# A change to a kernel

A Trainium2 kernel in raw Bass. Each change is traced through the code before it is run; then its result is given, and at the end why.

## The inputs

From the reference program:

~~~python
D_MODEL = 2048
BATCH = 1
SEQ = 256
DEPTH = 1
N_META = 16
GRID_W = 64
C_HY = 1024
HY_ORDER = 2
HY_EMB = 33
HY_HID = 64
SHORT_K = 3
C_FN = 1024
FN_GROUPS = 4
C_NA = 1024
NA_HEADS = 16
NA_HEAD_DIM = C_NA // NA_HEADS
NA_KH_MAX = 8
NA_KW = 16
NA_QB = 16
NA_KU = 32
N_BRANCH = 3
EPS = 1e-6
NEG_INF = -1e30
SPLIT_SIZES = ((HY_ORDER + 1) * C_HY, C_HY, C_FN, C_FN, 3 * C_NA, C_NA, N_BRANCH * D_MODEL)
N_IN = sum(SPLIT_SIZES)
kernel_name = 'hybrid_hyena_fnet_natten_encoder'
_drawn_inputs = setup_inputs
def setup_inputs(seed: int = 0) -> dict:
    key = jax.random.key(seed)
    ks = jax.random.split(key, 24)
    def nrm(k, shape, std):
        return std * jax.random.normal(k, shape, jnp.float32)
    L = SEQ + N_META
    decay0 = jnp.linspace(math.log(1e-2) / 1.5, math.log(1e-2) / 0.3, C_HY, dtype=jnp.float32)
    return {
        'x': nrm(ks[0], (BATCH, SEQ, D_MODEL), 1.0),
        'meta_tokens': nrm(ks[1], (N_META, D_MODEL), 1.0),
        'norm_g': 1.0 + nrm(ks[2], (DEPTH, D_MODEL), 0.02),
        'w_in': nrm(ks[3], (DEPTH, D_MODEL, N_IN), D_MODEL ** -0.5),
        'hy_conv_w': nrm(ks[4], (DEPTH, SHORT_K, (HY_ORDER + 1) * C_HY), SHORT_K ** -0.5),
        'hy_conv_b': nrm(ks[5], (DEPTH, (HY_ORDER + 1) * C_HY), 0.02),
        'hy_flt_w1': nrm(ks[6], (DEPTH, HY_EMB, HY_HID), HY_EMB ** -0.5),
        'hy_flt_b1': nrm(ks[7], (DEPTH, HY_HID), 0.1),
        'hy_flt_w2': nrm(ks[8], (DEPTH, HY_HID, HY_HID), HY_HID ** -0.5),
        'hy_flt_b2': nrm(ks[9], (DEPTH, HY_HID), 0.1),
        'hy_flt_w3': nrm(ks[10], (DEPTH, HY_HID, HY_HID), HY_HID ** -0.5),
        'hy_flt_b3': nrm(ks[11], (DEPTH, HY_HID), 0.1),
        'hy_flt_w4': nrm(ks[12], (DEPTH, HY_HID, HY_ORDER * 2 * C_HY), 0.5 * L ** -0.5),
        'hy_flt_freq': 1.0 + nrm(ks[13], (DEPTH, HY_HID), 0.1),
        'hy_decay': jnp.broadcast_to(decay0, (DEPTH, HY_ORDER, 2, C_HY)) + nrm(ks[14], (DEPTH, HY_ORDER, 2, C_HY), 0.1),
        'hy_skip': nrm(ks[15], (DEPTH, HY_ORDER, C_HY), 0.5),
        'na_rpb': nrm(ks[16], (DEPTH, NA_HEADS, 2 * NA_KH_MAX - 1, 2 * NA_KW - 1), 0.1),
        'na_meta_bias': nrm(ks[17], (DEPTH, NA_HEADS, N_META), 0.1),
        'w_branch_a': nrm(ks[18], (DEPTH, C_HY, D_MODEL), C_HY ** -0.5),
        'w_branch_b': nrm(ks[19], (DEPTH, C_FN, D_MODEL), C_FN ** -0.5),
        'w_branch_c': nrm(ks[20], (DEPTH, C_NA, D_MODEL), C_NA ** -0.5),
        'w_out': nrm(ks[21], (DEPTH, D_MODEL, D_MODEL), D_MODEL ** -0.5),
        'final_g': 1.0 + nrm(ks[22], (D_MODEL,), 0.02),
    }
def setup_inputs(seed=0):
    import zlib
    import numpy as np
    out = dict(_drawn_inputs(seed))
    spreads = {}
    factors = {'norm_g': 4.802,
     'hy_conv_b': 3.776,
     'na_rpb': 50.936,
     'na_meta_bias': 173.157,
     'final_g': 22.656}
    for name, (base, spread) in spreads.items():
        noise = np.random.default_rng([zlib.crc32(name.encode()), seed]).standard_normal(out[name].shape)
        drawn = base * np.exp(spread * noise) if base else spread * noise
        out[name] = jnp.asarray(drawn.astype(out[name].dtype))
    for name, factor in factors.items():
        out[name] = (out[name] * factor).astype(out[name].dtype)
    return out
~~~

## The kernel

This version passes the check below. Parts that the changes do not touch are left out, as marked.

~~~python
from contextlib import ExitStack
import math
import numpy as np
import concourse.bass as bass
from concourse import mybir
F32 = mybir.dt.float32
F32R = mybir.dt.float32r
ALU = mybir.AluOpType
ACT = mybir.ActivationFunctionType
D = 2048
L = 272
NM = 16
NG = L - NM
C = 1024
CC = 256
CH = C // CC
# ... lines 17 to 20 left out
HEADS = 16
HC = HEADS // CH
# ... lines 23 to 25 left out
HL = L // 2
TOK = [(NM, 128), (NM + 128, 128), (0, NM)]
BLOCKS = [("u", 0, L), ("q", 6 * C, NG), ("k", 7 * C, L), ("v", 8 * C, L), ("x1", C, L), ("x2", 2 * C, NG + 2),
          ("hgate", 3 * C, NG), ("fin", 4 * C, L), ("ngate", 9 * C, NG), ("fgate", 5 * C, NG)]
# ... lines 30 to 39 left out
STACK = 64 + NM
# ... lines 41 to 57 left out
    before = 2 + c * NBLK + BLOCK_AT[name] + 1
# ... lines 59 to 78 left out
def constants():
# ... lines 80 to 92 left out
    first, extra = slice(NM, NM + 128), slice(0, NM)
    te, to, tr = slice(NM, NM + 128), slice(NM + 128, L), slice(0, NM)
    is_even = 1.0 - FPOS[tr, None] % 2
    filt = two_parts(np.concatenate([cosk[te, first], sink[te, first], cosk[to, first], sink[to, first],
                                     cosk[te, extra], sink[te, extra], cosk[to, extra], sink[to, extra]], axis=1),
                     np.concatenate([cosk[tr, first] * is_even, sink[tr, first] * is_even,
                                     cosk[tr, first] * (1.0 - is_even), sink[tr, first] * (1.0 - is_even),
# ... lines 100 to 108 left out
    cos_rest, sin_rest = np.zeros((NM, NG)), np.zeros((NM, NG))
# ... lines 110 to 129 left out
def build(nc, x, meta, w_stream, filt_in, sym_in, fch_in, ftok_in, net_in, negt_in, mask_in, ident_in, params_in, w4,
          decay, rpb, mbias, final_g, out):
    y_dram = nc.dram_tensor("branch_y", [3, 128, 2 * CH, NG], F32, kind="Internal").ap()
    at = [(nc.sbuf_base + 63) // 64 * 64]
    def place(name, shape, dt=F32):
        t = nc.alloc_sbuf_tensor_at(name, shape, dt, offset=at[0])
        at[0] += (4 * int(np.prod(shape[1:])) + 63) // 64 * 64
        assert at[0] <= nc.sbuf_usable_end, (name, at[0])
        return t
# ... lines 139 to 157 left out
    ftok_hi = place("ftok_hi", [128, 6, NG], F32R)
    ftok_lo = place("ftok_lo", [128, 3, NG], F32R)
    filt_hi = place("filt_hi", [128, 2 * FSTACK - 2 * NM], F32R)
    filt_lo = place("filt_lo", [128, FSTACK], F32R)
    w4_at = at[0]
    w4s = place("w4s", [128, 2, CC])
    at[0] = w4_at
    w4_lo = place("w4_lo", [128, 2, CC], F32R)
    w4_hi = place("w4_hi", [128, 2, CC], F32R)
    absd = place("absd", [128, 2, CC])
    sd_rest = place("sd_rest", [128, 2, CC], F32R)
    kspec = place("kspec", [128, 2, 3, 2, CC])
    uT_hi = place("uT_hi", [128, 3, CC], F32R)
    uT_lo = place("uT_lo", [128, 2, CC], F32R)
    bias_t = place("bias_t", [128, HC, BT])
    rows_t = place("rows_t", [128, HC, RPB_W])
    meta_t = place("meta_t", [128, HC * NM])
# ... lines 175 to 182 stand in the diff
    attn_end = at[0]
    at[0] = attn_at
    sd_hi = place("sd_hi", [128, 2, 2, CC], F32R)
    sd_lo = place("sd_lo", [128, 2, 2, CC], F32R)
    hm = place("hm", [128, 2, CC])
    at[0] = attn_end
    x1 = place("x1", [128, 2, L])
    x2_at = at[0]
    x2 = place("x2", [128, 2, L])
    x2_end = at[0]
    at[0] = x2_at
    sd = place("sd", [128, 2, CC])
    at[0] = x2_end
    o = place("o", [128, 2, NG])
    ystage = place("ystage", [128, 2, NG])
    fold_at = at[0]
# ... lines 199 to 208 left out
    q_two = place("q_two", [128, HC, NG], F32R)
    k_hi = place("k_hi", [128, HC, L + NM], F32R)
    k_lo = place("k_lo", [128, HC, L + NM], F32R)
# ... lines 212 to 216 left out
    gate = place("gate", [128, 2, NG])
# ... lines 218 to 232 left out
    m_hi = place("m_hi", [128, KT, NG], F32R)
    m_lo = place("m_lo", [128, KT, NG], F32R)
    m_end = at[0]
    at[0] = mix_at
    y_raw = place("y_raw", [128, 3, 2 * CH * NG])
    at[0] = m_end
    yb_hi = place("yb_hi", [128, 3, 2 * CH, NG], F32R)
    yb_lo = place("yb_lo", [128, 3, 2 * CH, NG], F32R)
# ... lines 241 to 251 left out
    with ExitStack() as ctx:
        ps = ctx.enter_context(nc.psum_tensor("ps", [128, 8, 512], F32))
        def sem(name):
            return ctx.enter_context(nc.semaphore(name))
# ... lines 256 to 302 left out
        proj_read = sem("proj_read")
        t_mm = sem("t_mm")
        t_hi = sem("t_hi")
        t_lo = sem("t_lo")
        fwd_mm = sem("fwd_mm")
        y_full = sem("y_full")
        yhi_done = sem("yhi_done")
        ylo_done = sem("ylo_done")
        inv_mm = sem("inv_mm")
        fold_done = sem("fold_done")
        unfolded = sem("unfolded")
        s_mm = sem("s_mm")
        smax_done = sem("smax_done")
        exp_done = sem("exp_done")
        p_done = sem("p_done")
        pt_mm = sem("pt_mm")
# ... lines 319 to 324 stand in the diff
        n1_mm = sem("n1_mm")
        n1_hi = sem("n1_hi")
        n1_lo = sem("n1_lo")
        n2_mm = sem("n2_mm")
        ya_done = sem("ya_done")
        yb_done = sem("yb_done")
        yc_done = sem("yc_done")
        y_written = sem("y_written")
        b_landed = sem("b_landed")
        b_ready = sem("b_ready")
        y_landed = [sem(f"y_landed{i}") for i in range(3)]
        bhi_done = sem("bhi_done")
        blo_done = sem("blo_done")
        gate_done = sem("gate_done")
        br_read = sem("br_read")
        msum_done = sem("msum_done")
# ... lines 341 to 376 left out
        def _(pool):
# ... lines 378 to 380 left out
            def load_filter(g):
# ... lines 382 to 384 left out
                for rows in (slice(0, HID), slice(HID, 2 * HID)):
                    pool.dma_start(w4s[rows, :, :].rearrange("p d n -> p (d n)"), w4[g]).then_inc(w4_landed, 16)
                pool.dma_start(absd[:, :, :].rearrange("p d n -> p (d n)"),
                               decay[g].partition_broadcast(128)).then_inc(dec_landed, 16)
            for stacked in (sd_rest[0:STACK, :, :].rearrange("p d n -> p (d n)"), uT_hi[0:STACK, 2, :],
                            vT_rest[0:STACK, :], pT_rest[0:STACK, :]):
                nc.gpsimd.memset(stacked.bitcast(F32), 0.0).then_inc(zeroed, 1)
# ... lines 392 to 399 left out
            load_table("ftok", ftok_in, ftok_hi[:, :, :].rearrange("p a n -> p (a n)"),
                       ftok_lo[:, :, :].rearrange("p a n -> p (a n)"), 6 * NG)
            load_table("sym", sym_in, sym_hi[:, :], sym_lo[:, :], 7 * L)
            pool.wait_ge(mask_landed, 16)
            def load_bias_rows(c):
                for s in range(2):
                    src = bass.AP(rpb.tensor, c * (HC * RPB_R * RPB_C) + ((5 - s) * RPB_C + KW - GRID_W),
                                  [[1, GRID_W], [RPB_R * RPB_C, HC], [1, RPB_W]])
# ... lines 408 to 410 left out
            def make_bias(c):
                pool.wait_ge(b_landed, (c + 1) * 48)
                for hh in range(HC):
                    grid = bias_t[:, hh, NM:NM + 6 * GRID_W].rearrange("p (j k) -> p j k", j=6)
                    flat = rows_t[:, hh, :]
                    toeplitz = bass.AP(flat.tensor, flat.offset, [[flat.ap[0][0], 128], [RPB_C, 6], [1, GRID_W]])
                    msk = mask[:, :].rearrange("p (a k) -> p a k", a=1).broadcast_to([128, 6, GRID_W])
                    nc.gpsimd.tensor_tensor(grid, toeplitz, msk, ALU.add)
                for lo in (0, NM + 6 * GRID_W):
                    last = nc.gpsimd.tensor_copy(bias_t[:, :, lo:lo + NM], meta_t[:, :].rearrange("p (h m) -> p h m", h=HC))
# ... lines 421 to 426 left out
            nc.gpsimd.memset(y_hi[0:STACK, 2, :, :].rearrange("p r n -> p (r n)").bitcast(F32), 0.0).then_inc(zeroed, 1)
# ... lines 428 to 434 left out
            for c in range(LAST):
# ... lines 436 to 439 left out
                store_y(c, 2, yc_done)
                load_filter(2 * c + 3)
                store_y(c + 1, 1, yb_done)
                pool.wait_ge(smax_done, (c + 1) * HC)
# ... lines 444 to 450 left out
            store_y(LAST, 2, yc_done)
# ... lines 452 to 464 left out
        def _(pe):
            mm = nc.tensor.matmul
            def three(out_ap, a_hi, a_lo, b_hi, b_lo, first, last, skip=False):
                mm(out_ap, a_hi, b_hi, start=first, stop=False)
                mm(out_ap, a_hi, b_lo, start=False, stop=False)
                return mm(out_ap, a_lo, b_hi, start=False, stop=last)
            def stacked(out_ap, a, b, first, last):
                return mm(out_ap, a, b, start=first, stop=last)
            def mlp_matmul(layer):
                if layer == 0:
                    pe.wait_ge(first_landed, 16)
                    ins = mm(ps[0:HID, 3, 0:L], mlpw[0:EMB, 0:HID], zt[:, :], start=True, stop=True)
                else:
                    pe.wait_ge(mlp_sin, layer)
                    ins = mm(ps[0:HID, 3, 0:L], mlpw[:, HID * layer:HID * layer + HID], hid[:, :], start=True, stop=True)
# ... lines 480 to 490 left out
            def make_h4(g, tt):
                p, n = TOK[tt]
                bank = 6 + (tt == 1)
                if tt == 0:
# ... lines 495 to 497 left out
                    if g and g % 2 == 0:
                        pe.wait_ge(o_done, g // 2 * HC)
# ... lines 500 to 503 left out
                out_ap = ps[0:n, bank, :]
                mm(out_ap, hid_s[:, p:p + n], w4_hi[:, :, :].rearrange("p d n -> p (d n)"), start=True, stop=False)
                mm(out_ap, hid_s[:, p:p + n], w4_lo[:, :, :].rearrange("p d n -> p (d n)"), start=False,
                   stop=True).then_inc(h4_mm, 1)
            def even_or_odd(g, tt, done):
# ... lines 509 to 514 left out
                for ri in range(2):
                    out_ap = ps[:, bank, CC * ri:CC * ri + CC]
                    col = 256 * tt + 128 * ri
                    three(out_ap, filt_hi[:, col:col + 128], filt_lo[:, col:col + 128], sd_hi[:, tt, ri, :],
                          sd_lo[:, tt, ri, :], True, False)
                    col += FSTACK
                    last = stacked(out_ap, filt_hi[0:STACK, col:col + 128], sd_rest[0:STACK, ri, :], False, True)
# ... lines 522 to 526 left out
            def filter_f(g):
                bank = 7
                pe.wait_ge(kx_evac, g + 1)
                for ri in range(2):
                    out_ap = ps[0:NM, bank, CC * ri:CC * ri + CC]
                    for tt in range(2):
                        col = 512 + 2 * NM * tt + NM * ri
                        three(out_ap, filt_hi[:, col:col + NM], filt_lo[:, col:col + NM], sd_hi[:, tt, ri, :],
                              sd_lo[:, tt, ri, :], tt == 0, False)
                    col = FSTACK + 512 + NM * ri
                    last = stacked(out_ap, filt_hi[0:STACK, col:col + NM], sd_rest[0:STACK, ri, :], False, True)
                last.then_inc(kf_mm, 1)
            def proj_slab(w, bank, half, p0):
                for nt in range(2):
                    pe.wait_ge(lo_done, 2 * w + nt + 1)
                    for k in range(8):
                        cols = slice(128 * k, 128 * k + 128)
                        last = three(ps[:, bank + nt, 0:L - p0], w_hi[:, w % 2, nt, cols], w_lo[:, w % 4, nt, cols],
# ... lines 545 to 547 left out
            def first_slab():
                for nt in range(2):
                    pe.wait_ge(lo_done, nt + 1)
                    for k in range(8):
                        if nt == 0:
                            pe.wait_ge(xt_lo, k + 1)
                        cols = slice(128 * k, 128 * k + 128)
                        last = three(ps[:, nt, 0:L], w_hi[:, 0, nt, cols], w_lo[:, 0, nt, cols], xn_hi[:, k, :], xn_lo[:, k, :],
# ... lines 556 to 558 left out
            def turn(src, bank):
# ... lines 560 to 564 left out
                last.then_inc(t_mm, 1)
            def forward(f, bank):
                fp, fn = TOK[f]
                for ri in range(2):
                    out_ap = ps[0:fn, bank, CC * ri:CC * ri + CC]
                    main, rest = L * ri + fp, (4 + ri) * L + fp
                    three(out_ap, sym_hi[:, main:main + fn], sym_lo[:, main:main + fn], uT_hi[:, ri, :], uT_lo[:, ri, :],
                          True, False)
                    last = stacked(out_ap, sym_hi[0:STACK, rest:rest + fn], uT_hi[0:STACK, 2, :], False, True)
                last.then_inc(fwd_mm, 1)
            def inverse():
                for i in range(2):
                    for ri in range(2):
                        out_ap = ps[:, 4 + i, HL * ri:HL * ri + HL]
                        for f in range(2):
                            back = 2 * L + HL * (2 * f + ri)
                            three(out_ap, y_hi[:, f, ri, 128 * i:128 * i + 128], y_lo[:, f, ri, 128 * i:128 * i + 128],
                                  sym_hi[:, back:back + HL], sym_lo[:, back:back + HL], f == 0, False)
                        back = 6 * L + HL * ri
                        last = stacked(out_ap, y_hi[0:STACK, 2, ri, 128 * i:128 * i + 128], sym_hi[0:STACK, back:back + HL],
                                       False, True)
                last.then_inc(inv_mm, 1)
            def scores(hh):
                for a in range(2):
                    ks = slice(NM, NM + L) if a == 0 else slice(0, L)
                    q_both = q_two[:, hh, 128 * a:128 * a + 128]
                    mm(ps[:, 6 + a, 0:L], q_both, k_hi[:, hh, ks], start=True, stop=False)
                    last = mm(ps[:, 6 + a, 0:L], q_both, k_lo[:, hh, ks], start=False, stop=True)
                last.then_inc(s_mm, 1)
            def turn_p():
                for a in range(2):
                    g0 = 0 if a == 0 else NM
                    m0 = NG if a == 0 else 0
                    for kt in range(2):
                        nc.tensor.transpose(ps[:, 6, NG * kt + 128 * a:NG * kt + 128 * a + 128],
                                            sco[:, a, g0 + 128 * kt:g0 + 128 * kt + 128], ident[:, :])
# ... lines 601 to 612 stand in the diff
                for i in range(2):
                    last = three(ps[0:n, bank, cols], fi_hi[:, i, p:p + n], fi_lo[:, i, p:p + n], fch_hi[:, i, cols],
                                 fch_lo[:, i, cols], i == 0, i == 1)
                last.then_inc(n1_mm, 1)
            def fnet_tokens():
                for i in range(2):
                    out_ap = ps[:, 4, NG * i:NG * i + NG]
                    for ri in range(2):
                        tab = ri * (1 + i)
                        k0 = FK * ri + i
                        three(out_ap, p2_hi[:, ri, k0:k0 + 128], p2_lo[:, ri, k0:k0 + 128], ftok_hi[:, tab, :],
                              ftok_lo[:, tab, :], ri == 0, False)
                        last = stacked(out_ap, p2_hi[0:STACK, 2, k0:k0 + 128], ftok_hi[0:STACK, 3 + tab, :], False, ri == 1)
                last.then_inc(n2_mm, 1)
            def wide_slab(w, pair, a_hi, a_lo, k0, count, p0):
                for kh in range(2):
                    pe.wait_ge(lo_done, 2 * w + kh + 1)
                    for tt in range(2):
                        toks = slice(p0 + 128 * tt, p0 + 128 * tt + 128)
                        for kk in range(2):
                            k = k0 + 2 * kh + kk
                            cols = slice(WB * kk, WB * kk + WB)
                            last = three(ps[:, pair + tt, :], a_hi[:, k, toks], a_lo[:, k, toks], w_hi[:, w % 2, kh, cols],
# ... lines 636 to 664 left out
            for c in range(CH):
                for t in range(S1):
# ... lines 667 to 700 left out
                    if t == 4:
                        pe.wait_ge(t_lo, c * 3 + 1)
# ... lines 703 to 712 left out
                    if t == 8:
                        pe.wait_ge(p_done, c * HC + 1)
# ... lines 715 to 718 left out
                    if t == 9:
                        pe.wait_ge(pt_lo, c * HC + 1)
                        scores(1)
                        pe.wait_ge(t_lo, c * 3 + 2)
                        pe.wait_ge(ylo_done, c * 6 + 3)
                        inverse()
                    if t in (10, 12, 14):
                        hh = (t - 8) // 2
                        pe.wait_ge(pt_lo, c * HC + hh)
                        pe.wait_ge(smax_done, c * HC + hh + 1)
                        attend(hh - 1)
                        pe.wait_ge(p_done, c * HC + hh + 1)
                        turn_p()
                    if t in (11, 13):
                        hh = (t - 7) // 2
                        pe.wait_ge(o_done, c * HC + hh - 1)
                        scores(hh)
# ... lines 736 to 738 left out
                    if t == 12:
                        pe.wait_ge(t_lo, c * 3 + 3)
# ... lines 741 to 745 left out
                    if t == 15:
                        pe.wait_ge(ylo_done, c * 6 + 6)
                        inverse()
                        pe.wait_ge(o_done, c * HC + 3)
# ... lines 750 to 770 left out
            def pair_free(kind):
                former = FORMER.get(kind)
                if former is None:
                    if kind == ("branch", 0, 0):
                        pe.wait_ge(unfolded, 2 * CH)
                    elif kind == ("gate", 0, 1):
                        pe.wait_ge(o_done, CH * HC)
# ... lines 778 to 788 left out
            def turn_merged(j):
                pair = pair_free(("turn", j))
                pe.wait_ge(msum_done, j + 1)
                for k in range(4):
                    for tt in range(2):
                        last = nc.tensor.transpose(ps[:, pair + k // 2, NG * (k % 2) + 128 * tt:NG * (k % 2) + 128 * tt + 128],
# ... lines 795 to 810 left out
            def last_slabs(pair):
                for tt in range(2):
                    toks = slice(128 * tt, 128 * tt + 128)
                    for q in (2, 3):
                        for kh in range(2):
# ... lines 816 to 818 left out
                            for kk in range(2):
                                k = 4 * q + 2 * kh + kk
                                cols = slice(WB * kk, WB * kk + WB)
                                last = three(ps[:, pair + tt, :], m_hi[:, k, toks], m_lo[:, k, toks],
# ... lines 823 to 834 left out
        def _(act):
            A = nc.scalar.activation
            def split(w, part):
# ... lines 838 to 840 left out
                A(w_hi[:, w % 2, part, :], raw[:, w % 4, 1024 * part:1024 * part + 1024], ACT.Copy).then_inc(hi_done, 1)
# ... lines 842 to 844 left out
            def square(t):
# ... lines 846 to 849 left out
                A(ps[0:n, 4:8, :].rearrange("p a n -> p (a n)"), xin[0:n, t, :], ACT.Square,
                  accum_out=stat[0:n, t:t + 1]).then_inc(x_sq, 1)
            def deviation(t, squares_):
                n = TOK[t][1]
                act.wait_ge(x_sq, squares_)
                A(stat[0:n, 8 + t:9 + t], stat[0:n, t:t + 1], ACT.Sqrt, scale=1.0 / D, bias=stat[0:n, 11:12]).then_inc(x_std, 1)
            def sine(layer):
                act.wait_ge(mlp_red, layer + 1)
                A(hid[:, :], red[:, 0, :], ACT.Sin).then_inc(mlp_sin, 1)
            def turned_high(ks):
                for k in ks:
                    act.wait_ge(xt_mm, k + 1)
                    A(xn_hi[:, k, :], ps[:, 4 + k % 4, 0:L], ACT.Copy, scale=params[:, NGC + k:NGC + k + 1]).then_inc(xt_hi, 1)
            act.wait_ge(eps_set, 1)
            A(stat[:, 15:16], stat[:, 11:12], ACT.Sin)
# ... lines 865 to 878 left out
            def weights4(g):
                act.wait_ge(w4_landed, 32 * g + 32)
                A(w4_hi[:, :, :], w4s[:, :, :], ACT.Copy).then_inc(w4hi_done, 1)
                act.wait_ge(dec_landed, 16 * g + 16)
                A(absd[:, :, :], absd[:, :, :], ACT.Abs).then_inc(dec_abs, 1)
# ... lines 884 to 886 left out
            def envelope(g, tt):
# ... lines 888 to 890 left out
                A(envel[0:n, m % 2, :, :], absd[0:n, :, :], ACT.Exp, scale=negt[0:n, tt:tt + 1]).then_inc(env_done, 1)
            def sd_high(g, tt):
                n = TOK[tt][1]
                act.wait_ge(sd_done, 3 * g + tt + 1)
                if tt < 2:
                    ins = A(sd_hi[:, tt, :, :], sd[:, :, :], ACT.Copy)
                else:
                    A(sd_rest[0:n, :, :], sd[0:n, :, :], ACT.Copy)
                    ins = A(sd_rest[32:32 + n, :, :], sd[0:n, :, :], ACT.Copy)
                ins.then_inc(sdhi_done, 1)
            def keep_x(g):
# ... lines 902 to 905 left out
                A(kspec[:, o_, 0, :, :].rearrange("p r n -> p (r n)"), ps[:, 7, :], ACT.Copy).then_inc(kx_evac, 1)
            def keep_f(g):
                act.wait_ge(kf_mm, g + 1)
                A(kspec[0:NM, g % 2, 2, :, :].rearrange("p r n -> p (r n)"), ps[0:NM, 7, :],
                  ACT.Copy).then_inc(kf_evac, 1)
# ... lines 911 to 913 left out
            A(hid_s[0:HID, :], hid[:, :], ACT.Copy).then_inc(hid_hi, 1)
# ... lines 915 to 953 left out
            def evac(c, name, b):
# ... lines 955 to 957 left out
                src16 = ps[:, bank:bank + 2, 0:NG]
                if name in ("u", "x1", "x2"):
# ... lines 960 to 962 left out
                    for i in range(2):
                        ins = A(dst[:, i, p0:L], ps[:, bank + i, 0:L - p0], ACT.Identity,
                                bias=params[:, bass.ds(c * 2 + (CB + t0 + i), 1)],
                                scale=params[:, bass.ds(c * 2 + (CW + 24 + t0 + i), 1)])
                elif name == "q":
                    for hh in range(HC):
                        r = slice(64 * (hh % 2), 64 * (hh % 2) + 64)
                        ins = A(q_two[r, hh, :].rearrange("p (r n) -> p r n", r=4),
                                ps[r, bank + hh // 2, 0:NG].rearrange("p (r n) -> p r n", r=4)[:, :, ::-1], ACT.Copy, scale=0.125)
                elif name == "k":
                    act.wait_ge(yb_done, c + 1)
                    for odd in range(2):
                        for rows in (0, 64):
                            ins = A(k_hi[rows:rows + 64, odd:HC:2, 0:L], ps[64 * odd:64 * odd + 64, bank:bank + 2, 0:L], ACT.Copy)
                    ins.then_inc(khi_done, 1)
                    act.wait_ge(khi_done, c + 1)
                    ins = A(k_hi[:, :, L:L + NM], k_hi[:, :, 0:NM].bitcast(F32), ACT.Copy)
                elif name == "fin":
                    act.wait_ge(fi_done, c + 2)
                    A(fi_hi[:, :, :], fi[:, :, :], ACT.Copy).then_inc(fihi_done, 1)
                    return
                else:
                    done, turns = {"hgate": (yb_done, c + 1), "ngate": (ya_done, c + 1), "fgate": (yc_done, c + 1)}[name]
                    if turns:
                        act.wait_ge(done, turns)
                    if name == "hgate":
                        act.wait_ge(s_mm, c * HC + HC)
                    ins = A(gate[:, :, :], src16, ACT.Tanh, scale=0.5)
                ins.then_inc(a_ev, 1)
            def turned(n_th, done, dst, rest, bank, ready, w=CC, twin=32):
                act.wait_ge(ready, n_th)
# ... lines 994 to 999 stand in the diff
                    act.wait_ge(y_full, c * 6 + (3 * order + f + 1))
                    ins = A(y_hi[0:n, f, :, :], prod[0:n, 2, :, :], ACT.Copy)
                    if f == 2:
                        ins = A(y_hi[32:32 + n, f, :, :], prod[0:n, 2, :, :], ACT.Copy)
                    ins.then_inc(yhi_done, 1)
            def soft(c, hh):
                act.wait_ge(smax_done, c * HC + hh + 1)
                for a in range(2):
                    ins = A(sco[:, a, :], sco[:, a, :], ACT.Exp, bias=stat[:, 2 + a:3 + a], accum_out=stat[:, 4 + a:5 + a])
                ins.then_inc(exp_done, 1)
            def split_branch(b):
                act.wait_ge(y_landed[b], 16)
                A(yb_hi[:, b, :, :].rearrange("p k n -> p (k n)"), y_raw[:, PLACE[b], :], ACT.Copy).then_inc(bhi_done, 1)
            def gated(j, b):
                m = 3 * j + b
                act.wait_ge(half_used, 2 * (W2 + S2 * j + 6 * b + 4))
# ... lines 1016 to 1020 left out
                A(mgate[:, m % 2, :, :], ps[:, pair:pair + 2, :], ACT.Sigmoid).then_inc(gate_done, 1)
            def channels_high(f, second):
                if not second:
                    for r in range(2):
                        half = slice(FK * r, FK * r + FK)
                        act.wait_ge(n1_mm, f * 3 + r + 1)
                        A(p2_hi[:, r, half], ps[:, 4 + r, half], ACT.Copy).then_inc(n1_hi, 1)
                else:
                    act.wait_ge(n1_mm, f * 3 + 3)
                    for row in (0, 32):
                        ins = A(p2_hi[row:row + NM, 2, :], ps[0:NM, 4, 0:2 * FK], ACT.Copy)
# ... lines 1032 to 1040 left out
                if p == 3:
                    act.wait_ge(zeroed, 5)
                    channels_high(0, False)
                    evac(-1, "fgate", 9)
            for c in range(0, CH):
                for t in range(S1):
                    filter_step(c, t, 0)
                    split(slab_of(c, t) + 2, 0)
                    filter_step(c, t, 1)
                    split(slab_of(c, t) + 2, 1)
                    filter_step(c, t, 2)
                    if t == 3:
                        turned(c * 3 + 1, t_hi, uT_hi[:, 0:2, :], uT_hi[:, 2, :], 4, t_mm)
                    if t % 2 and BLOCKS[t // 2][0] != "v" and (c < LAST or t not in (15, 19)):
                        evac(c, BLOCKS[t // 2][0], t // 2)
                    if t == 4:
# ... lines 1057 to 1067 stand in the diff
                        turned(c * 3 + 3, t_hi, uT_hi[:, 0:2, :], uT_hi[:, 2, :], 4, t_mm)
                    if t == 12:
                        spectra(c, (0, 1), 1)
                    if t == 13:
                        spectra(c, (2,), 1)
                    if t == 0 and c == 0:
                        channels_high(0, True)
                    if t in (16, 17) and c < LAST:
                        channels_high(c + 1, t == 17)
                    if c == LAST and t == 18:
                        split_branch(0)
                    if c == LAST and t == 19:
                        gated(0, 0)
            def merged_high(j):
                act.wait_ge(mt_mm, j + 1)
                pair = PAIR["turn", j]
                A(m_hi[:, 4 * j:4 * j + 4, :].rearrange("p k n -> p (k n)"),
                  ps[:, pair:pair + 2, :].rearrange("p a n -> p (a n)"), ACT.Copy).then_inc(mhi_done, 1)
# ... lines 1086 to 1094 left out
            def squares(i, tt):
                act.wait_ge(h_sum, 2 * i + tt + 1)
                A(fjunk[:, tt, WB * i:WB * i + WB], h[:, tt, WB * i:WB * i + WB], ACT.Square,
                  accum_out=fsq[:, tt, i:i + 1]).then_inc(f_sq, 1)
            A(stat[:, 12:13], ident[:, 0:1], ACT.Sqrt)
# ... lines 1100 to 1107 left out
            for tt in range(2):
                squares(JW - 1, tt)
                act.wait_ge(f_var, tt + 1)
                A(stat[:, 8 + tt:9 + tt], stat[:, 4 + tt:5 + tt], ACT.Sqrt).then_inc(f_std, 1)
            act.wait_ge(f_rstd, 2)
            act.wait_ge(hg_done, 2 * JW)
            A(hg[:, 1, D // 2:], hg[:, 1, D // 2:], ACT.Copy, scale=stat[:, 7:8]).then_inc(f1_done, 1)
# ... lines 1115 to 1117 left out
        def _(dve):
            V = nc.vector
            def lo_part(dst, src, hi):
                return V.tensor_tensor(dst, src, hi.bitcast(F32), ALU.subtract)
            def split(w, part):
                dve.wait_ge(hi_done, 2 * w + part + 1)
                lo_part(w_lo[:, w % 4, part, :], raw[:, w % 4, 1024 * part:1024 * part + 1024],
# ... lines 1125 to 1134 left out
            def mlp_layer(layer):
                dve.wait_ge(mlp_mm, layer + 1)
                link(V.tensor_scalar(red[:, 0, :], ps[0:HID, 3, 0:L], mlpw[:, 3 * HID + layer:3 * HID + layer + 1],
                                     mlpw[:, 3 * HID + 3:3 * HID + 4], ALU.add, ALU.mult))
                link(V.tensor_scalar(red[:, 1, :], red[:, 0, :], 1.0 / TWO_PI, MAGIC, ALU.mult, ALU.add))
                link(V.tensor_scalar(red[:, 2, :], red[:, 1, :], -MAGIC, None, ALU.add))
# ... lines 1141 to 1143 left out
                link(V.scalar_tensor_tensor(red[:, 1, :], red[:, 2, :], -c1, red[:, 0, :], ALU.mult, ALU.add))
                link(V.scalar_tensor_tensor(red[:, 3, :], red[:, 2, :], -c2, red[:, 1, :], ALU.mult, ALU.add))
                link(V.scalar_tensor_tensor(red[:, 1, :], red[:, 2, :], -c3, red[:, 3, :], ALU.mult, ALU.add))
# ... lines 1147 to 1157 left out
            def weights4_low(g):
                dve.wait_ge(w4hi_done, g + 1)
                lo_part(w4_lo[:, :, :], w4s[:, :, :], w4_hi[:, :, :]).then_inc(w4lo_done, 1)
# ... lines 1161 to 1169 left out
            for cols in (slice(0, D // 2), slice(D // 2, D)):
# ... lines 1171 to 1182 left out
            lo_part(hid_s[HID:2 * HID, :], hid[:, :], hid_s[0:HID, :]).then_inc(hid_done, 1)
            turned_low(range(12, KT))
            def sum_and_difference(g, tt):
# ... lines 1186 to 1196 left out
                V.tensor_tensor(sd[0:n, 0, :], hm[0:n, 0, :], hm[0:n, 1, :], ALU.add)
                V.tensor_tensor(sd[0:n, 1, :], hm[0:n, 0, :], hm[0:n, 1, :], ALU.subtract).then_inc(sd_done, 1)
            def sd_low(g, tt):
                n, m = TOK[tt][1], 3 * g + tt
                dve.wait_ge(sdhi_done, m + 1)
                if tt < 2:
                    lo_part(sd_lo[:, tt, :, :], sd[:, :, :], sd_hi[:, tt, :, :]).then_inc(sdlo_done, 1)
                else:
                    lo_part(sd_rest[64:64 + n, :, :], sd[0:n, :, :], sd_rest[0:n, :, :]).then_inc(sdlo_done, 1)
            def both_bins(g):
# ... lines 1207 to 1212 left out
                V.tensor_tensor(even, even, odd, ALU.add).then_inc(k_done, 1)
# ... lines 1214 to 1251 left out
            def fold_fin(c, src, b):
# ... lines 1253 to 1257 left out
                V.tensor_tensor(fi[:, :, NM:NM + 128], src[:, :, 1:129], fi[:, :, NM + 128:L], ALU.add)
                link(V.tensor_tensor(fi[:, :, 0:7], src[:, :, 129:136], fi[:, :, 7:14], ALU.add))
                V.tensor_tensor(fi[:, :, NM + 128:L], src[:, :, 1:129], fi[:, :, NM + 128:L], ALU.subtract)
                V.tensor_tensor(fi[:, :, 7:14], src[:, :, 129:136], fi[:, :, 7:14], ALU.subtract).then_inc(fi_done, 1)
            def evac(c, name, b):
                bank = bank_of(c, b)
                src = ps[:, bank:bank + 2, 0:L]
                src16 = ps[:, bank:bank + 2, 0:NG]
# ... lines 1266 to 1273 left out
                if name in ("u", "x1", "x2"):
                    dst = {"u": u, "x1": x1, "x2": x2}[name]
                    t0 = {"u": 0, "x1": 8, "x2": 16}[name]
                    def tap(j, i, to, frm):
                        return V.scalar_tensor_tensor(dst[:, i, to], ps[:, bank + i, frm],
                                                      params[:, bass.ds(c * 2 + (CW + 24 * j + t0 + i), 1)], dst[:, i, to],
                                                      ALU.mult, ALU.add)
                    p0 = L - BLOCKS[b][2]
                    tap(0, 0, slice(p0 + 1, L), slice(0, L - p0 - 1))
                    link(tap(0, 1, slice(p0 + 1, L), slice(0, L - p0 - 1)))
                    tap(2, 0, slice(p0, L - 1), slice(1, L - p0))
                    ins = tap(2, 1, slice(p0, L - 1), slice(1, L - p0))
                elif name == "q":
                    for hh in range(HC):
                        r, other = (slice(64 * ((hh + n) % 2), 64 * ((hh + n) % 2) + 64) for n in range(2))
                        ins = V.scalar_tensor_tensor(q_two[other, hh, :].rearrange("p (r n) -> p r n", r=4),
                                                     ps[r, bank + hh // 2, 0:NG].rearrange("p (r n) -> p r n", r=4)[:, :, ::-1], 0.125,
                                                     q_two[r, hh, :].rearrange("p (r n) -> p r n", r=4).bitcast(F32),
                                                     ALU.mult, ALU.subtract)
                elif name == "k":
                    dve.wait_ge(h4_read, 6 * c + 6)
                    for odd in range(2):
                        r = slice(64 * odd, 64 * odd + 64)
                        for rows in (0, 64):
                            ins = lo_part(k_lo[rows:rows + 64, odd:HC:2, 0:L], ps[r, bank:bank + 2, 0:L],
                                          k_hi[r, odd:HC:2, 0:L])
                    link(ins)
                    ins = V.tensor_copy(k_lo[:, :, L:L + NM], k_lo[:, :, 0:NM].bitcast(F32))
                elif name == "fin":
                    dve.wait_ge(fihi_done, c + 2)
                    ins = lo_part(fi_lo[:, :, :], fi[:, :, :], fi_hi[:, :, :])
                else:
                    ins = V.scalar_tensor_tensor(gate[:, :, :], gate[:, :, :], 1.0, src16, ALU.add, ALU.mult)
                ins.then_inc(proj_read, 1)
            def turned(n_th, hi_ready, done, dst, hi, rest, bank, w=CC, row=64):
                dve.wait_ge(hi_ready, n_th)
                lo_part(dst, ps[:, bank, :].rearrange("p (t n) -> p t n", t=2), hi)
                lo_part(rest[row:row + NM], ps[0:NM, bank + 1, 0:w], rest[0:NM]).then_inc(done, 1)
            def spectra(c, fs, order):
                for f in fs:
# ... lines 1314 to 1324 left out
                    V.tensor_tensor(prod[0:n, 2, 1, :], prod[0:n, 1, 0, :], prod[0:n, 1, 1, :], ALU.add).then_inc(y_full, 1)
                    dve.wait_ge(yhi_done, c * 6 + nth)
                    lo_part(y_lo[0:n, f, :, :] if f < 2 else y_hi[64:64 + n, f, :, :], prod[0:n, 2, :, :],
                            y_hi[0:n, f, :, :]).then_inc(ylo_done, 1)
            def fold(src):
                mirror = src[:, :, ::-1]
                V.tensor_tensor(folded[:, :, NM:NM + 128], src[:, :, 0:128], mirror[:, :, 0:128], ALU.add)
                V.tensor_tensor(folded[:, :, NM + 128:L], src[:, :, 0:128], mirror[:, :, 0:128], ALU.subtract)
                V.tensor_tensor(folded[:, :, 0:NM // 2], src[:, :, 128:HL], mirror[:, :, 128:HL], ALU.add)
                V.tensor_tensor(folded[:, :, NM // 2:NM], src[:, :, 128:HL], mirror[:, :, 128:HL],
                                ALU.subtract).then_inc(fold_done, 1)
            def unfold(c, src, skip, p0):
                for i in range(2):
                    by = params[:, c * 2 + skip + i:c * 2 + skip + i + 1]
                    V.scalar_tensor_tensor(u[:, i, p0:HL], src[:, i, p0:HL], by, ps[:, 4 + i, p0:HL], ALU.mult, ALU.add)
                    ins = V.scalar_tensor_tensor(u[:, i, HL:L][:, ::-1], src[:, i, HL:L][:, ::-1], by, ps[:, 4 + i, 0:HL],
                                                 ALU.mult, ALU.add)
                link(ins)
                V.tensor_tensor(u[:, :, p0:HL], u[:, :, p0:HL], ps[:, 4:6, HL + p0:L], ALU.add)
                V.tensor_tensor(u[:, :, HL:L][:, :, ::-1], u[:, :, HL:L][:, :, ::-1], ps[:, 4:6, HL:L],
                                ALU.subtract).then_inc(unfolded, 1)
                dve.wait_ge(unfolded, 2 * c + (2 if p0 else 1))
            def biased(c, hh):
                if hh == 0:
                    dve.wait_ge(b_ready, c + 1)
                dve.wait_ge(s_mm, c * HC + hh + 1)
                V.memset(stat[:, 11:12], 0.0)
                for a in range(2):
                    b0 = NM + 2 * GRID_W if a == 0 else 0
                    ins = V.tensor_tensor_reduce(sco[:, a, :], ps[:, 6 + a, 0:L], bias_t[:, hh, b0:b0 + L], 1.0, -3.0e38,
                                                 ALU.add, ALU.max, stat[:, 6 + a:7 + a])
                link(ins)
                V.tensor_scalar(stat[:, 2:4], stat[:, 6:8], -1.0, None, ALU.mult).then_inc(smax_done, 1)
            def normalized(c, hh):
                dve.wait_ge(exp_done, c * HC + hh + 1)
                link(V.reciprocal(stat[:, 8:10], stat[:, 4:6]))
# ... lines 1361 to 1371 stand in the diff
                        dve.wait_ge(n1_hi, f * 3 + r + 1)
                        half = slice(FK * r, FK * r + FK)
                        lo_part(p2_lo[:, r, half], ps[:, 4 + r, half], p2_hi[:, r, half]).then_inc(n1_lo, 1)
                else:
                    dve.wait_ge(n1_hi, f * 3 + 3)
                    lo_part(p2_hi[64:64 + NM, 2, :], ps[0:NM, 4, 0:2 * FK], p2_hi[0:NM, 2, :]).then_inc(n1_lo, 1)
            def fourier_gated(f, gate_read):
                dve.wait_ge(n2_mm, f + 1)
                if f:
                    dve.wait_ge(y_written, f * 48)
                dve.wait_ge(proj_read, gate_read)
                V.scalar_tensor_tensor(ystage[:, :, :], ps[:, 4, :].rearrange("p (i n) -> p i n", i=2), 0.5,
                                       gate[:, :, :], ALU.mult, ALU.mult).then_inc(yb_done, 1)
            def split_branch(b):
                dve.wait_ge(bhi_done, b + 1)
                lo_part(yb_lo[:, b, :, :].rearrange("p k n -> p (k n)"), y_raw[:, PLACE[b], :],
# ... lines 1388 to 1400 left out
            for c in range(0, CH):
                for t in range(S1):
# ... lines 1403 to 1406 left out
                    filter_step(c, t, 1)
                    split(slab_of(c, t) + 2, 1)
                    if t == 2:
                        dve.wait_ge(proj_read, blocks_read(c, "u"))
                        if c:
                            dve.wait_ge(t_mm, c * 3)
                        fold(u)
                    filter_step(c, t, 2)
                    if t in (7, 9, 11, 13):
                        normalized(c, (t - 7) // 2)
                    if t == 3:
                        turned(c * 3 + 1, t_hi, t_lo, uT_lo[:, :, :], uT_hi[:, 0:2, :], uT_hi[:, 2, :], 4)
                    if t % 2 and (c < LAST or t not in (15, 19)):
                        evac(c, BLOCKS[t // 2][0], t // 2)
                    if t == 0 and c == 0:
                        channels_low(0, True)
                    if t == 1 and c == 0:
# ... lines 1424 to 1437 stand in the diff
                        link(V.tensor_tensor(x1[:, :, :], x1[:, :, :], u[:, :, :], ALU.mult))
                        dve.wait_ge(t_mm, c * 3 + 1)
                        fold(x1)
                    if t == 11:
                        turned(c * 3 + 3, t_hi, t_lo, uT_lo[:, :, :], uT_hi[:, 0:2, :], uT_hi[:, 2, :], 4)
                    if t == 12:
                        spectra(c, (0, 1), 1)
                    if t == 13:
                        spectra(c, (2,), 1)
                    if t == 15:
                        dve.wait_ge(inv_mm, c * 2 + 2)
                        unfold(c, x1, SK + 8, NM)
                        link(V.tensor_tensor(u[:, :, NM:L], u[:, :, NM:L], x2[:, :, NM:L], ALU.mult))
                        dve.wait_ge(y_written, c * 48 + 16)
                        V.scalar_tensor_tensor(ystage[:, :, :], u[:, :, NM:L], 0.5, gate[:, :, :], ALU.mult, ALU.mult).then_inc(ya_done, 1)
                        attended(c, 3)
                    if t in (16, 17) and c < LAST:
                        channels_low(c + 1, t == 17)
                    if t == 17:
                        dve.wait_ge(y_written, c * 48 + 32)
                        dve.wait_ge(proj_read, blocks_read(c, "ngate"))
                        V.scalar_tensor_tensor(ystage[:, :, :], o[:, :, :], 0.5, gate[:, :, :], ALU.mult, ALU.mult).then_inc(yc_done, 1)
# ... lines 1460 to 1463 left out
            def merged_low(j):
                dve.wait_ge(mhi_done, j + 1)
                pair = PAIR["turn", j]
                lo_part(m_lo[:, 4 * j:4 * j + 4, :].rearrange("p k n -> p (k n)"),
                        ps[:, pair:pair + 2, :].rearrange("p a n -> p (a n)"),
                        m_hi[:, 4 * j:4 * j + 4, :].rearrange("p k n -> p (k n)")).then_inc(mlo_done, 1)
            def weighted(j, b):
# ... lines 1471 to 1480 left out
                else:
                    V.tensor_tensor(mterm[:, :, :], mgate[:, m % 2, :, :], ps[:, pair:pair + 2, :], ALU.mult).then_inc(br_read, 1)
                    dve.wait_ge(br_read, m + 1)
                    ins = V.tensor_tensor(msum[:, :, :], msum[:, :, :], mterm[:, :, :], ALU.add)
# ... lines 1485 to 1497 left out
            def add_block(i, tt):
                cols = slice(WB * i, WB * i + WB)
# ... lines 1500 to 1505 left out
                V.tensor_tensor(h[:, tt, cols], h[:, tt, cols], ps[:, PAIR["out", i] + tt, :], ALU.add).then_inc(h_sum, 1)
# ... lines 1507 to 1518 left out
            def reciprocal_deviation(tt):
                dve.wait_ge(f_sq, 2 * JW - 1 + tt)
                link(V.tensor_reduce(stat[:, tt:tt + 1], fsq[:, tt, :], mybir.AxisListType.X, ALU.add))
                V.tensor_scalar(stat[:, 4 + tt:5 + tt], stat[:, tt:tt + 1], 1.0 / D, EPS, ALU.mult, ALU.add).then_inc(f_var, 1)
# ... lines 1523 to 1532 left out
def slab_stream(w_in, wa, wb, wc, wo):
    def slab(w, k0, c0):
        return w[k0:k0 + 1024, c0:c0 + CC].reshape(8, 128, 2, 128).transpose(1, 2, 0, 3).reshape(128, 8 * CC)
    turned = np.concatenate([np.arange(128), np.arange(CC - 1, 127, -1)])
    by_chunk = (np.arange(CH)[:, None] * CC + turned[None, :]).reshape(-1)
# ... lines 1538 to 1564 left out
def kernel(x, meta_tokens, norm_g, w_in, hy_conv_w, hy_conv_b, hy_flt_w1, hy_flt_b1, hy_flt_w2, hy_flt_b2, hy_flt_w3,
# ... lines 1566 to 1573 left out
    arrays = {
# ... lines 1575 to 1590 left out
        "mbias": host(na_meta_bias)[0].reshape(CH, HC * NM),
# ... lines 1592 to 1596 left out
    out = nc.dram_tensor("out", [NG, D], F32, kind="ExternalOutput").ap()
    build(nc, out=out, **args)
    r = run_bass_kernel_spmd(nc, [arrays], core_ids=[0])
    return r.results[0]["out"].reshape(1, NG, D)
~~~

## The check

Each version is built for the chip and then run in the instruction-level simulator with its race detector on. The run must end, and the outputs must be finite and agree with the reference within bounds. A version can fail by a data race, a semaphore race, a deadlock, NaN or inf, wrong values, a read of memory that it has not written, or a refusal by the build. The simulator fills memory that was never written with NaN and refuses most reads of bytes that still belong to an earlier tile.

## Change 1, to the kernel above

~~~diff
--- before.py
+++ after.py
@@ -175,8 +175,7 @@
     vT_rest = place("vT_rest", [128, CC], F32R)
     pT_rest = place("pT_rest", [128, NG], F32R)
     attn_at = at[0]
-    vT_hi = place("vT_hi", [128, 2, CC], F32R)
-    vT_lo = place("vT_lo", [128, 2, CC], F32R)
+    v_two = place("v_two", [128, 2 * HC, 128], F32R)
     pT_hi = place("pT_hi", [128, 2, NG], F32R)
     pT_lo = place("pT_lo", [128, 2, NG], F32R)
     sco = place("sco", [128, 2, L])
@@ -319,6 +318,7 @@
         pt_hi = sem("pt_hi")
         pt_lo = sem("pt_lo")
         pv_mm = sem("pv_mm")
+        o_half = sem("o_half")
         o_done = sem("o_done")
         fi_done = sem("fi_done")
         fihi_done = sem("fihi_done")
@@ -601,12 +601,13 @@
                     last = nc.tensor.transpose(ps[0:NM, 7, 128 * a:128 * a + 128], sco[:, a, m0:m0 + NM], ident[:, :])
                 last.then_inc(pt_mm, 1)
             def attend(hh):
-                i = hh // 2
-                for t in range(2):
-                    three(ps[:, 7, NG:2 * NG], vT_hi[:, t, 128 * i:128 * i + 128], vT_lo[:, t, 128 * i:128 * i + 128],
-                          pT_hi[:, t, :], pT_lo[:, t, :], t == 0, False)
-                stacked(ps[:, 7, NG:2 * NG], vT_rest[0:STACK, 128 * i:128 * i + 128], pT_rest[0:STACK, :], False,
-                        True).then_inc(pv_mm, 1)
+                out_ap = ps[:, 7, NG:2 * NG]
+                first, second = (v_two[:, HC * t + hh, :] for t in range(2))
+                mm(out_ap, first, pT_hi[:, 0, :], start=True, stop=False)
+                mm(out_ap, first, pT_lo[:, 0, :], start=False, stop=False)
+                mm(ps[0:64, 7, NG:2 * NG], vT_rest[0:STACK, 64 * hh:64 * hh + 64], pT_rest[0:STACK, :], start=False, stop=False)
+                mm(out_ap, second, pT_hi[:, 1, :], start=False, stop=False)
+                mm(out_ap, second, pT_lo[:, 1, :], start=False, stop=True).then_inc(pv_mm, 1)
             def fnet_channels(t, bank):
                 p, n = TOK[t]
                 cols = (slice(0, FK + 1), slice(FK - 1, 2 * FK), slice(0, 2 * FK))[t]
@@ -994,6 +995,21 @@
                 A(dst, ps[:, bank, :].rearrange("p (t n) -> p t n", t=2), ACT.Copy)
                 A(rest[0:NM], ps[0:NM, bank + 1, 0:w], ACT.Copy)
                 A(rest[twin:twin + NM], ps[0:NM, bank + 1, 0:w], ACT.Copy).then_inc(done, 1)
+            def turned_values(c):
+                act.wait_ge(t_mm, c * 3 + 2)
+                A(v_two[:, :, 0:64], ps[:, 4, :].rearrange("p (b n) -> p b n", n=64), ACT.Copy)
+                A(vT_rest[0:NM], ps[0:NM, 5, 0:CC], ACT.Copy)
+                A(vT_rest[32:32 + NM], ps[0:NM, 5, 0:CC], ACT.Copy).then_inc(t_hi, 1)
+            def attended(c, hh):
+                r = slice(64 * (hh % 2), 64 * (hh % 2) + 64)
+                low = slice(64 - 64 * (hh % 2), 128 - 64 * (hh % 2))
+                act.wait_ge(pv_mm, c * HC + hh + 1)
+                if hh < HC - 1:
+                    act.wait_ge(pt_mm, c * HC + hh + 2)
+                if c and hh < 2:
+                    act.wait_ge(yc_done, c)
+                A(o[r, hh // 2, :].rearrange("p (r n) -> p r n", r=4),
+                  ps[low, 7, NG:2 * NG].rearrange("p (r n) -> p r n", r=4)[:, :, ::-1], ACT.Copy).then_inc(o_half, 1)
             def spectra(c, fs, order):
                 for f in fs:
                     n = TOK[f][1]
@@ -1057,11 +1073,16 @@
                         spectra(c, (0, 1), 0)
                     if t == 5:
                         keep_f(2 * c + 1)
+                    if t == 6:
                         spectra(c, (2,), 0)
+                    if t in (10, 12, 14):
+                        attended(c, (t - 10) // 2)
+                    if t == 15:
+                        attended(c, 3)
                     if t in (8, 10, 12, 14):
                         turned(c * HC + (t - 6) // 2, pt_hi, pT_hi[:, :, :], pT_rest, 6, pt_mm, NG, 64)
                     if t == 8:
-                        turned(c * 3 + 2, t_hi, vT_hi[:, :, :], vT_rest, 4, t_mm)
+                        turned_values(c)
                     if t in (7, 9, 11, 13):
                         soft(c, (t - 7) // 2)
                     if t == 11:
@@ -1361,11 +1382,16 @@
                 for a in range(2):
                     ins = V.tensor_scalar(sco[:, a, :], sco[:, a, :], stat[:, 8 + a:9 + a], None, ALU.mult)
                 ins.then_inc(p_done, 1)
+            def turned_values(c):
+                dve.wait_ge(t_hi, c * 3 + 2)
+                lo_part(v_two[:, :, 64:128], ps[:, 4, :].rearrange("p (b n) -> p b n", n=64), v_two[:, :, 0:64])
+                lo_part(vT_rest[64:64 + NM], ps[0:NM, 5, 0:CC], vT_rest[0:NM]).then_inc(t_lo, 1)
             def attended(c, hh):
                 r = slice(64 * (hh % 2), 64 * (hh % 2) + 64)
-                dve.wait_ge(pv_mm, c * HC + hh + 1)
-                V.tensor_copy(o[r, hh // 2, :].rearrange("p (r n) -> p r n", r=4),
-                              ps[r, 7, NG:2 * NG].rearrange("p (r n) -> p r n", r=4)[:, :, ::-1]).then_inc(o_done, 1)
+                dve.wait_ge(o_half, c * HC + hh + 1)
+                rows = o[r, hh // 2, :].rearrange("p (r n) -> p r n", r=4)
+                V.tensor_tensor(rows, rows, ps[r, 7, NG:2 * NG].rearrange("p (r n) -> p r n", r=4)[:, :, ::-1],
+                                ALU.add).then_inc(o_done, 1)
             def channels_low(f, second):
                 if not second:
                     for r in range(2):
@@ -1424,14 +1450,14 @@
                         fourier_gated(0, 2)
                     if t == 4:
                         spectra(c, (0, 1), 0)
-                    if t == 5:
+                    if t == 6:
                         spectra(c, (2,), 0)
                     if t in (8, 10, 12, 14):
                         turned(c * HC + (t - 6) // 2, pt_hi, pt_lo, pT_lo[:, :, :], pT_hi[:, :, :], pT_rest, 6, NG, 32)
                     if t in (10, 12, 14):
                         attended(c, (t - 10) // 2)
                     if t == 8:
-                        turned(c * 3 + 2, t_hi, t_lo, vT_lo[:, :, :], vT_hi[:, :, :], vT_rest, 4)
+                        turned_values(c)
                     if t == 9:
                         dve.wait_ge(inv_mm, c * 2 + 1)
                         unfold(c, u, SK, 0)
~~~

### Trace

1. The diff, in order.
   - `vT_hi` and `vT_lo` become one tile, `v_two [128, 8, 128]`.
   - A semaphore `o_half` is added.
   - `attend` is rewritten as five matmuls into bank 7, columns 256:512. One of them writes only partitions 0:64.
   - ACT gains `turned_values` (banks 4 and 5 to `v_two` and `vT_rest`) and `attended` (bank 7 to `o`).
   - ACT runs `spectra(c, (2,), 0)` at t=6 instead of t=5, `attended` at t=10, 12, 14 and 15, and `turned_values` at t=8.
   - DVE gains `turned_values`. Its `attended` becomes an add gated by `o_half`, and its `spectra(2)` moves to t=6.

2. Space. The old pair took 2·(2·256·4) = 4096 bytes and `v_two` takes 8·128·4 = 4096. Every later address is unchanged. The overlay `sd_hi` (2·2·256·4 = 4096) covers exactly `v_two`, as it covered the pair.

3. Does the interleaved layout break the overlay order? DVE now writes low parts across all of the `sd_hi` bytes, not only the upper half. Its write waits on `t_hi` at c*3+2, which follows `t_mm` at c*3+2. PE reads `sd_hi` for g=2c+1 in the matmuls behind `keep_f(2 * c + 1)`, which ACT awaits at t=5, before its own t=8 work. Both writers therefore come after those reads. The filter step lines for the next g are left out, but `make_h4` waits `o_done` at g//2*HC before an even g, after the last `attend`.

4. Indexing. Bank 4 holds (t, 256 channels). Split by n=64 it gives b = 4t + head, and `attend` reads `v_two[:, HC * t + hh, :]`, so head 3 reads b=3 and b=7. Columns 0:64 are high and 64:128 low, so output rows 0:64 hold v_hi·(p_hi+p_lo) and rows 64:128 hold v_lo·(p_hi+p_lo). The old layout used channel 128·i + 64·(hh%2) = 64·hh, the same channels.

5. The 16 remaining keys. `vT_rest` has high at rows 0 and 32 and low at row 64. `pT_rest` has high at 0 (twin 64) and low at 32. The product over 80 rows gives hi·hi + hi·lo + lo·hi. It goes to rows 0:64 only, so it is counted once. The gap rows 16:32 and 48:64 are zeroed by Pool at the start.

6. Are the accumulate flags sound with a half-height matmul inside the group? The first matmul has `start=True` on 128 partitions and sets the bits of columns 256:512 in all four quadrants. The Trainium skill's PSUM page gives the clear as bank times written quadrants, and a matmul without the flag adds where the bit is set. The 64-row one adds in quadrants 0 and 1, and the last two add everywhere. The transposed meta columns 0:256 lose only bits, not data. K=80 with output partition 0 is a legal shape.

7. Recombination. For hh=0, r=0:64 and low=64:128: ACT puts the low product in `o[0:64]` and DVE adds rows 0:64. For hh=1, r=64:128 and low=0:64: ACT copies the high product and DVE adds rows 64:128, the low product. For hh=3 it is the same with index 1. Both sides use the same `[:, :, ::-1]`. DVE has one PSUM input and one SBUF input, and the ACT copy moves 64 partitions between starts 0 and 64, so the operands are legal.

8. Can ACT read bank 7 while PE writes it? For c=0, hh=0, PE at t=10 issues `attend(0)`, waits `p_done` 2, then `turn_p`, which writes bank 7 columns 0:256. ACT waits `pv_mm` 1 and also `pt_mm` 2, so the transposes have finished. PE's next bank 7 write is `scores(2)` at t=11, behind `o_done` 1, which follows DVE's add, which follows `o_half` 1. For hh=2 the waits are `pv_mm` 3 and `pt_mm` 4, and the printed PE wait of 3 on `o_done` at t=15 covers what follows. For hh=3 no `turn_p` follows in the chunk; the next user waits `o_done` at a multiple of 4.

9. ACT against DVE in bank 7. `biased(1)` reads banks 6 and 7, but PE waits `smax_done` 2 before `attend(0)`, so it is over. DVE's `turned` at t=10 waits `pt_hi` 2, which ACT posts in `turned` after its `attended(0)`. DVE's add waits `o_half` 1. At t=15 ACT reads alone, then DVE adds. No overlap remains.

10. The bytes of `o`. At chunk c, DVE reads all of it at t=17 and posts `yc_done`. In chunk 1 ACT's first write waits `yc_done` 1; for hh=1 likewise. For hh=2 and 3 ACT's earlier satisfied wait stands on the same engine. The first read of `o` by the add always follows the ACT write through `o_half`. `o_half` has one incrementing engine, and thresholds rise 1, 2, 3, 4, then 5.

11. Does ACT's earlier blocking close a cycle? At t=10 it needs `pt_mm` 2, from `p_done` 2, from DVE t=9, from ACT `soft` t=9. At t=12 it needs `pt_mm` 3, from `p_done` 3, needing `scores(2)`, which needs `o_done` 1: supplied at t=10. At t=13 `hgate` waits `s_mm` 4, needing `o_done` 2, from ACT's t=12. At t=15 the `fin` evacuation precedes `attended(3)`; PE needs `ylo_done` 6 (t=13) and `o_done` 3 (t=14). Nothing points forward.

12. The `v` turning. Waits are `t_mm` at c*3+2, `t_hi` at c*3+2 and `t_lo` at c*3+2, the numbers previously passed to `turned`. PE waits that `t_lo` at t=9, before `inverse` reuses bank 4 and before `attend(0)` at t=10 reads `v_two`.

13. Moved `spectra(2)`. Both engines move together, so the yhi/ylo handshake keeps its order. The printed consumer is PE at t=9, `ylo_done` at c*6+3, still later than t=6. A PE wait on it at t=6 or earlier, ahead of that step's slab, would stall the weight splits; those PE lines are left out, as is the bank used by `forward(2)`. The printed rhythm has PE at step t using DVE results of step t-1, and `turn` of `v` belongs near t=8, so no printed line makes a cycle.

14. Weighing. Arithmetic, space, operand legality and the semaphore chain all close. The riskiest new access is ACT's read of bank 7 next to `turn_p`, closed by `act.wait_ge(pt_mm, c * HC + hh + 2)`, with `act.wait_ge(yc_done, c)` guarding `o`. The residual doubt is the unprinted PE code around t=5 to t=8. The forecast is that the version should pass.

Verdict before the run: it passes the check (chance of passing: 87 in 100).

### Result

The version passed the check. It also gave the right result on a Trainium2 chip.

## Why change 1 passed

A near version failed with a data race:

~~~text
PsumBankConflict: PSUM bank conflict (core 0): DVE READ(ps) and the earlier Activation READ(ps) both use PSUM bank 7, partitions 0-31, and nothing orders them: the earlier instruction is Activation instruction #138 and engine DVE is only synchronized with Activation instructions through #137.
Prior Instruction I-8764 : ACT Activation wait:S[pv_mm]>=2 out=[dt.float32@o_91_set+32768:[[512, 64], [1, 256]]] in=[dt.float32@ps_set+3903:[[4096, 64], [64, 4], [-1, 64]], 0, 1, 0] func=ActivationFunctionType.Copy  update:S[o_half]++1
[cut]
~~~

From that version to this one:

~~~diff
--- before.py
+++ after.py
@@ -1005,4 +1005,6 @@
                 low = slice(64 - 64 * (hh % 2), 128 - 64 * (hh % 2))
                 act.wait_ge(pv_mm, c * HC + hh + 1)
+                if hh < HC - 1:
+                    act.wait_ge(pt_mm, c * HC + hh + 2)
                 if c and hh < 2:
                     act.wait_ge(yc_done, c)
@@ -1072,11 +1074,12 @@
                     if t == 5:
                         keep_f(2 * c + 1)
+                    if t == 6:
                         spectra(c, (2,), 0)
-                    if t in (8, 10, 12, 14):
-                        turned(c * HC + (t - 6) // 2, pt_hi, pT_hi[:, :, :], pT_rest, 6, pt_mm, NG, 64)
                     if t in (10, 12, 14):
                         attended(c, (t - 10) // 2)
                     if t == 15:
                         attended(c, 3)
+                    if t in (8, 10, 12, 14):
+                        turned(c * HC + (t - 6) // 2, pt_hi, pT_hi[:, :, :], pT_rest, 6, pt_mm, NG, 64)
                     if t == 8:
                         turned_values(c)
@@ -1448,5 +1451,5 @@
                     if t == 4:
                         spectra(c, (0, 1), 0)
-                    if t == 5:
+                    if t == 6:
                         spectra(c, (2,), 0)
                     if t in (8, 10, 12, 14):
~~~

The easiest place to break was bank 7, where the new ACT read `ps[low, 7, NG:2 * NG]` joins DVE's read of the transposed remainder `ps[0:NM, bank + 1, 0:w]`.

In the near version, ACT ran `turned` before `attended` at t=10, 12 and 14. DVE's `turned` waits only on `pt_hi`, so that wait did not cover the `attended` behind it. The message shows this. The ACT read has `S[pv_mm]>=2`, so c=0, hh=1 and partitions 0 to 63. Its offset is 3903 = 7·512 + 256 + 63. DVE was synchronized only through #137, the instruction before it. The DVE read is not named; it is likely that of `turned` at t=12, behind `pt_hi` 3.

Here `attended` stands before `turned` on ACT, so the `pt_hi` increment comes after the `o` copy and DVE's wait covers it. The swap takes away the cover that `turned`'s `pt_mm` wait gave against `turn_p` writing bank 7. `act.wait_ge(pt_mm, c * HC + hh + 2)` restores it; its absence alone is not run.

The rule is in the message and the Trainium skill's PSUM page: two engines may not touch one bank and quadrant unordered, even for two reads in disjoint columns.

The trace in hindsight. The forecast was right. Step 9 decided it: DVE's `turned` at t=10 waits `pt_hi` 2, "which ACT posts in `turned` after its `attended(0)`". That order is exactly what the near version lacked. Step 8 took up the other side, `turn_p` against the ACT read: `pv_mm` 1 with `pt_mm` 2, and `pv_mm` 3 with `pt_mm` 4, recount correctly. Step 14 ranked the `pt_mm` wait as the key line; the near failure points to the order in step 9 as its equal. Steps 8, 11 and 13 rested partly on left-out PE lines; step 13 leaned on a "printed rhythm". The pass settles the doubt about the move to t=6, and the 64-row matmul inside the group is borne out by the chip run.

To carry over. When a PSUM read moves to another engine, list every read of that bank and quadrant by the engine that had it, other columns included, and check, for each that comes after the new read, that a semaphore waited on at or before it is incremented after the new read. If calls are reordered for this, restore the waits that the call moved later had supplied.
